# A change to a kernel

A Trainium2 kernel in raw Bass. Each change is traced through the code before it is run; then its result is given, and at the end why.

## The inputs

From the reference program:

~~~python
D_MODEL = 1024
BATCH = 1
SEQ = 256
DEPTH = 2
N_HEADS_MLA = 8
MLA_QK_NOPE = 64
MLA_QK_ROPE = 32
MLA_V = 64
MLA_Q_RANK = 768
MLA_KV_RANK = 256
MLA_QK = MLA_QK_NOPE + MLA_QK_ROPE
N_HEADS_SB = 8
SB_HEAD = 64
N_HEADS_MOBA = 8
MOBA_HEAD = 64
MOBA_BLOCK = 256
MOBA_TOPK = 3
MOBA_Q_CHUNK = 32
Q_BLOCK = 128
ROPE_THETA = 500000.0
PARTIAL_ROPE_DIM = MOBA_HEAD // 4
D_FF = 4 * D_MODEL
N_BRANCH = 3
EPS = 1e-6
NEG_INF = -1e30
W_MLA = N_HEADS_MLA * MLA_V
W_SB = N_HEADS_SB * SB_HEAD
W_MOBA = N_HEADS_MOBA * MOBA_HEAD
IN_SPLITS = (MLA_Q_RANK, MLA_KV_RANK, MLA_QK_ROPE, 3 * W_SB, 3 * W_MOBA, N_BRANCH * D_MODEL)
D_IN = sum(IN_SPLITS)
SPLIT_POINTS = [int(v) for v in np.cumsum(IN_SPLITS)[:-1]]
N_A_LAYERS = DEPTH // 2
N_B_LAYERS = DEPTH - N_A_LAYERS
N_DENSE = (DEPTH + 1) // 2
N_MOE = DEPTH // 2
ROPE_THETA_2 = 10000.0
LN_EPS = 1e-5
DN_ALPHA = (2.0 * DEPTH) ** 0.25
DN_BETA = (8.0 * DEPTH) ** -0.25
RET_HEADS = 4
RET_DK = D_MODEL // RET_HEADS
NSA_HEADS = 16
def setup_inputs(seed=0):
    out = dict(first_inputs(seed))
    for name, value in second_inputs(seed + 1).items():
        if name != "x":
            out[name + "_2"] = value
    return out
def setup_inputs(seed=0):
    import zlib
    import numpy as np
    out = dict(_drawn_inputs(seed))
    spreads = {}
    factors = {'norm1_g': 3.93,
     'q_norm_g': 8.0,
     'kv_norm_g': 8.0,
     'ret_gn_g_2': 17.796,
     'cmp_k_pe_2': 8.0,
     'cmp_k_w1_2': 2.858,
     'cmp_v_pe_2': 3.748}
    for name, (base, spread) in spreads.items():
        noise = np.random.default_rng([zlib.crc32(name.encode()), seed]).standard_normal(out[name].shape)
        drawn = base * np.exp(spread * noise) if base else spread * noise
        out[name] = __import__('jax').numpy.asarray(drawn.astype(out[name].dtype))
    for name, factor in factors.items():
        out[name] = (out[name] * factor).astype(out[name].dtype)
    return out
~~~

## The kernel

This version passes the check below. Parts that the changes do not touch are left out, as marked.

~~~python
from contextlib import ExitStack
import numpy as np
import concourse.bass as bass
from concourse import mybir
F32 = mybir.dt.float32
F32R = mybir.dt.float32r
BF16 = mybir.dt.bfloat16
I32 = mybir.dt.int32
ALU = mybir.AluOpType
ACT = mybir.ActivationFunctionType
AX = mybir.AxisListType.X
P = 128
S = 256
NT = S // P
D = 1024
DEPTH = 2
RING = 4
# ... lines 18 to 20 left out
UCOLS = 512
USIZE = UROWS * UCOLS
KB = D // P
# ... lines 24 to 31 left out
EPS, LN_EPS = 1e-6, 1e-5
NEG = -1e30
ALPHA = (2.0 * DEPTH) ** 0.25
RET_H, RET_DK, RET_DV = 4, 256, 512
RET_OUT = [(kg, n) for kg in range(6) for n in (1, 0)]
NSA_H, NSA_G = 16, 4
CMP_LEN, CMP_STRIDE, N_CMP, CMP_HID = 32, 16, 15, 256
# ... lines 39 to 44 stand in the diff
FIRST_LOADS = [m for n in (2, 0) for u in range(4) for m in (4 * n + u, 4 * n + 4 + u)]
def modulation_schedule():
    chunks, after, own = [(0, "b", i * 512, i * 512) for i in range(4)], [-2] * FIRST_MODS, [True] * FIRST_MODS
# ... lines 48 to 60 left out
MOD_CHUNKS, MOD_AFTER, MOD_OWN = modulation_schedule()
# ... lines 62 to 118 left out
class Counts:
# ... lines 120 to 122 left out
    def at(self, name, more=0):
        v = self.n.get(name, 0) + more
        for reg, stride in self.loops:
            if stride.get(name):
                v = reg * stride[name] + v
        return v
    def add(self, name, k=1):
        self.n[name] = self.n.get(name, 0) + k
# ... lines 131 to 152 left out
        unit = self.n["unit"] - 1
# ... lines 154 to 157 left out
    def parity(self, name):
        assert all(s.get(name, 0) % 2 == 0 for _, s in self.loops)
        return self.n.get(name, 0) % 2
# ... lines 161 to 168 left out
    before, loops = dict(c.n), c.loops
# ... lines 170 to 182 left out
def program(nc, a, consts, decays, out):
    ctx = ExitStack()
    with ctx:
# ... lines 186 to 203 left out
        gain_b = sb("gain_b", [P, D])
        att = sb("att", [P, 6144])
        rope_tab = sb("rope_tab", [P, NT, 2 * (16 + 8)])
        st = sb("st", [P, 160])
# ... lines 208 to 212 left out
        zero = sb("zero", [1, UCOLS], BF16)
        posi = sb("posi", [P, NT], I32)
        rounds = sb("rounds", [1, 1], I32)
        ps = ctx.enter_context(nc.psum_tensor("ps", [P, 8, 512], F32))
# ... lines 217 to 225 left out
        onehotT = [sb(f"onehotT{b}", [P, S], F32R) for b in range(2)]
        spare = sb("spare", [P, 3, USIZE])
        eh, el = (sb(f"out_{part}", [P, D], F32R)[:, :] for part in ("hi", "lo"))
        router_h, router_l = (sb(f"router_{part}", [P, KB, N_EXP], F32R)[:, :, :] for part in ("hi", "lo"))
        def k_(name):
            return const[:, CONST_AT[name][0]:CONST_AT[name][1]]
        ident = k_("ident")
# ... lines 233 to 236 left out
        unit_used = sem("unit_used")
# ... lines 238 to 240 left out
        t_ready = sem("t_ready")
        t_hi = sem("t_hi")
        t_lo = sem("t_lo")
# ... lines 244 to 248 left out
        act_ready = sem("act_ready")
# ... lines 250 to 254 left out
        comb_ready = sem("comb_ready")
        comb_free = sem("comb_free")
        gain_a_ready, gain_b_ready = sem("gain_a_ready"), sem("gain_b_ready")
        gain_a_used, gain_b_used = sem("gain_a_used"), sem("gain_b_used")
# ... lines 259 to 264 left out
        out_hi, out_lo = sem("out_hi"), sem("out_lo")
# ... lines 266 to 273 left out
        stored = sem("stored")
# ... lines 275 to 305 left out
        CW = NSA_G * N_CMP
# ... lines 307 to 315 left out
        router = mod_a[:, 512:576].rearrange("p (k n) -> p k n", k=KB)
# ... lines 317 to 322 left out
        CH = NH * N_CMP
# ... lines 324 to 327 left out
        NSA_GROUPS = [(s, kind, t, h0, n) for s in range(2) for kind in range(2) for t, h0, n in HEAD_GROUPS]
# ... lines 329 to 335 left out
        now = [route[:, 80:86], route[:, 86:92]]
# ... lines 337 to 343 left out
        def pe_program(pe, c):
# ... lines 345 to 351 left out
            def source(e):
                c.add("src")
                e.wait_ge(src_ready, c.at("src"))
            def unit(e, lhs, tiles, k0, banks, width, first, last, blocks=UROWS, at=0):
                slot, _ = c.slot()
# ... lines 357 to 373 left out
            def half_unit(e, lhs, t, ahead, k0, bank, width, first, last, blocks=UROWS, at=0):
                slot, _ = c.slot(ahead)
# ... lines 376 to 387 left out
            def by_tile(e, lhs, group, between={}, tell=False):
                for t in range(NT):
                    for i, (k0, banks, width, first, last, blocks, at) in enumerate(group):
# ... lines 391 to 397 left out
                        mm.then_inc(unit_used, 1)
# ... lines 399 to 401 left out
            def tile_turns(src, t):
                def piece(e):
                    source(e)
                    for b in range(0, KB, 4):
                        bank = 6 + c.parity("t")
                        e.wait_ge(t_lo, c.at("t", 1))
                        for j in range(4):
                            tr = e.transpose(ps[:, bank, j * P:(j + 1) * P], src(t, b + j), ident)
                        tr.then_inc(t_ready, 1)
                        c.add("t")
                return piece
            def from_turns(src, second):
                return {(0, 0): [lambda e: e.wait_ge(t_lo, c.at("t", 1))], (0, second): [turned],
# ... lines 415 to 430 left out
            def chunk(e, lhs, tiles, rows, width=UCOLS, k0=0):
                side = c.parity("chunk")
                e.wait_ge(evac_act, c.at("chunk", 1))
                e.wait_ge(evac_dve, c.at("chunk", 1))
                for i in range(units_of(rows)):
# ... lines 436 to 451 stand in the diff
                    e.wait_ge(t_lo, c.at("t", 1))
                    for j in range(2):
                        for t in range(tiles):
                            tr = e.transpose(ps[:, bank, (j * tiles + t) * P:(j * tiles + t + 1) * P],
                                             src(t, b + j), ident)
                    tr.then_inc(t_ready, 1)
                    c.add("t")
            def turned(e):
                e.wait_ge(t_lo, c.at("t", 2))
            def job(e, fill):
                side = c.parity("job")
                name, done = (("job_a", job_act), ("job_d", job_dve))[side]
                e.wait_ge(done, c.at(name, 1))
# ... lines 465 to 467 left out
            def side_job(e, fill):
                e.wait_ge(t_lo, c.at("t", 2))
# ... lines 470 to 474 left out
            def sum_modulation(e):
                n = c.n.get("mod", 0)
                e.wait_ge(t_lo, c.at("t", 2))
                e.wait_ge(job_dve, c.at("job_d", 1))
                e.wait_ge(mod_used, 4 * n + 4)
                e.matmul(ps[:, 7, :], k_("ones"), mod_sum[:, n % 2, :], start=True, stop=True).then_inc(mod_summed, 1)
                c.add("mod")
                c.add("job_d")
            def wide_turns(src, at, d, first, n=2):
                def piece(e):
                    for h in range(first, first + 2 * n, 2):
                        def fill(e, bank):
                            for j in range(2):
                                for t in range(NT):
                                    tr = e.transpose(ps[0:d, bank, (j * NT + t) * P:(j * NT + t + 1) * P],
# ... lines 490 to 514 left out
            def side_turns(g):
                def piece(e):
                    c.add("prob")
                    e.wait_ge(prob_ready, c.at("prob"))
                    for half in range(2):
                        def fill(e, bank):
                            for j in range(4):
                                at = (half * 4 + j) * P
                                tr = e.transpose(ps[:, bank, j * P:(j + 1) * P], side_p[g % 2][:, at:at + P], ident)
# ... lines 524 to 612 left out
            def own_turns(e, i):
                e.wait_ge(own_prob, i + 1)
                for half in range(2):
                    def fill(e, bank):
                        for j in range(4):
                            at = (half * 4 + j) * P
                            tr = e.transpose(ps[:, bank, j * P:(j + 1) * P], own_p[i % 2][:, at:at + P], ident)
# ... lines 620 to 775 left out
                def at(w, *pieces):
                    c.weave.setdefault(base + SIDE + w, []).extend(pieces)
# ... lines 778 to 868 left out
            def retention(e):
# ... lines 870 to 872 left out
                def at(i, *pieces):
                    c.weave.setdefault(i, []).extend(pieces)
                def wide_turn(base, b):
                    def fill(e, bank):
                        for j in range(2):
                            for t in range(NT):
                                tr = e.transpose(ps[:, bank, (j * NT + t) * P:(j * NT + t + 1) * P],
# ... lines 880 to 941 left out
            def sparse_attention(e):
                base, X = c.n.get("unit", 0), (xh, xl, P)
                def src(t, b):
                    return x[:, t, b * P:(b + 1) * P]
                def at(i, *pieces):
                    c.weave.setdefault(base + i, []).extend(pieces)
                def block_turns(w):
                    def piece(e):
# ... lines 950 to 954 left out
                        for g in range(0, NSA_G, 2):
                            def fill(e, bank):
                                for j in range(2):
                                    for t in range(NT):
                                        at = w * 512 + (g + j) * P
                                        tr = e.transpose(ps[:, bank, (j * NT + t) * P:(j * NT + t + 1) * P],
# ... lines 961 to 964 left out
                def hidden_turns(e):
                    for w in range(2):
                        def fill(e, bank):
                            for b in range(2):
                                tr = e.transpose(ps[:, bank, b * CW:(b + 1) * CW], cmp_hid[w][:, b * P:(b + 1) * P],
# ... lines 970 to 1013 left out
                source(e)
                turn(e, lambda t, b: work[:, t, b * P:(b + 1) * P], KB)
                turned(e)
# ... lines 1017 to 1026 stand in the diff
                        for part, r in ((xh, router_h), (xh, router_l), (xl, router_h)):
                            mm = e.matmul(ps[0:N_EXP, bank, 0:S], r[:, b, :], part[:, b, :],
                                          start=n == 0, stop=n == 3 * KB - 1)
                            n += 1
                    return mm
                job(e, fill)
                clear(e)
# ... lines 1034 to 1039 stand in the diff
                        e.matmul(ps[:, bank, 0:N_EXP], k_("earlier"), sel[:, t, :], start=True, stop=t == 0)
                        if t:
                            e.matmul(ps[:, bank, 0:N_EXP], k_("ones"), sel[:, 0, :], start=False, stop=True)
# ... lines 1043 to 1048 stand in the diff
                    def columns(half, part):
                        def fill(e, bank):
# ... lines 1051 to 1057 left out
                    def rows(t):
                        return lambda e: job(e, lambda e, bank: e.transpose(ps[:, bank, 0:P],
                                                                            onehot[b][:, t, :].bitcast(F32), ident))
                    return [columns(half, part) for half in range(2) for part in (xth, xtl)] + [rows(t) for t in range(NT)]
# ... lines 1062 to 1068 stand in the diff
                            w = slice(n * 512, (n + 1) * 512)
                            e.matmul(ps[:, 4 + n, :], onehotT[b][:, t * P:(t + 1) * P], eh[:, w], start=True, stop=False)
                            e.matmul(ps[:, 4 + n, :], onehotT[b][:, t * P:(t + 1) * P], el[:, w], start=False,
# ... lines 1072 to 1078 stand in the diff
                    before = {4 + i: [piece] for i, piece in enumerate(scatter(1 - b))}
                    before[7].append(lambda e: clear_sums(e, EXPERT))
# ... lines 1081 to 1083 left out
                    else:
# ... lines 1085 to 1088 left out
                        e.sem_inc(pe_tick, 1)
# ... lines 1090 to 1126 left out
            def first_sum(e, half, through, first):
                e.wait_ge(first_used, through)
                e.matmul(ps[:, 2 * half + 1, :], k_("ones"), mod_sum[:, half, :], start=first, stop=True).then_inc(mod_summed, 1)
# ... lines 1130 to 1146 left out
        def act_program(act, c):
            def split(e, ahead):
                slot, _ = c.slot(ahead)
# ... lines 1150 to 1157 left out
            def pass_units(e, n, pieces={}, first=0):
                for i in range(n):
                    split(e, LEAD)
                    c.add("unit")
                    for piece in c.passed():
                        piece(e)
                    for piece in pieces.get(first + i, ()):
                        piece(e)
# ... lines 1166 to 1218 left out
            def vec(e):
                c.add("vec")
                e.wait_ge(vec_ready, c.at("vec"))
# ... lines 1222 to 1378 left out
                def at(w, *pieces):
                    c.weave.setdefault(base + SIDE + w, []).extend(pieces)
# ... lines 1381 to 1460 left out
                def at(i, *pieces):
                    c.weave.setdefault(i, []).extend(pieces)
# ... lines 1463 to 1487 left out
            def sparse_attention(e):
                base = c.n.get("unit", 0)
                def at(i, *pieces):
                    c.weave.setdefault(base + i, []).extend(pieces)
                def twice_values(e):
                    e.drain()
                    e.wait_ge(evac_dve, c.at("chunk", 2))
                    for t in range(NT):
                        src = proj[:, t, 256:512].rearrange("p (g r d) -> p g r d", g=NSA_G, r=1)
                        e.activation(work[:, t, 512:1024].rearrange("p (g r d) -> p g r d", g=NSA_G, r=2),
                                     src.broadcast_to([P, NSA_G, 2, HD]), ACT.Copy).then_inc(key_ready, 1)
                def rounded(w):
                    def piece(e):
                        vec(e)
                        e.activation(flat_h[w], flat[w], ACT.Copy).then_inc(act_ready, 1)
                    return piece
                def gelu(w):
                    def piece(e):
                        e.wait_ge(unit_used, c.at("unit", RING - 1))
# ... lines 1507 to 1509 left out
                    return lambda e: jobs(e, own_head_turns(plain)[n:n + 2])
# ... lines 1511 to 1516 stand in the diff
                at(8, rounded(1))
# ... lines 1518 to 1520 left out
                at(24, heads(6))
# ... lines 1522 to 1527 stand in the diff
                        continue
                    side = c.parity("chunk")
                    c.add("chunk")
                    at_, through = NSA_COLUMNS[name], c.at("unit", RING)
                    def evacuate(e, side=side, at_=at_, through=through):
                        e.wait_ge(unit_used, through)
# ... lines 1534 to 1542 left out
            def shift_copy(w, g):
                def copy(e, bank):
                    src = ps[:, bank, :].rearrange("p (g s) -> p g s", g=2)
                    e.activation(kv_shift[w][0:HD, g:g + 2, :], src[0:HD], ACT.Copy)
                    return e.activation(kv_shift[w][HD:P, g:g + 2, 0:S - 1], src[HD:P, :, 1:S], ACT.Copy)
# ... lines 1548 to 1557 stand in the diff
                e.activation(rt[:, 0:16], rt[:, 0:16], ACT.Exp).then_inc(act_ready, 1)
                jobs(e, [plain(place[:, t, :], lambda bank: ps[:, bank, 0:16]) for t in range(NT)])
                vec(e)
# ... lines 1561 to 1567 stand in the diff
                    step(e, hidden_e[0], EXPERT, {} if last else gather_pieces(jobs, gather_jobs(plain, 1 - b)))
                    loop(e, c, D_FFE // 512 - 3, lambda e, s: step(e, hidden_e[0], EXPERT))
                    if not last:
                        step(e, hidden_e[0], EXPERT)
                    else:
# ... lines 1573 to 1578 stand in the diff
                    activate(e, EXPERT)
                    def two(e, i):
# ... lines 1581 to 1588 left out
            act.activation(c_col[:, :], st[:, 16:24], ACT.Silu).then_inc(act_ready, 1)
            vec(act)
            act.activation(st[:, 32:128], st[:, 32:128], ACT.Sin).then_inc(act_ready, 1)
# ... lines 1592 to 1595 left out
            act.activation(st[:, 8:10], st[:, 0:2], ACT.Sqrt, bias=k_("eps"), scale=1.0 / D).then_inc(act_ready, 1)
            for u in range(LEAD - 1):
                split(act, u)
            turn(act, xh, KB, by_tile=(0,))
            split(act, LEAD - 1)
            for l in range(DEPTH):
                layer(act, l)
            retention(act)
# ... lines 1604 to 1611 stand in the diff
            return {0: [of(0)], 1: [of(1)], 2: [of(2)], 3: [of(3)], 6: [of(4)], 7: [of(5)]}
        def gather_jobs(plain, b):
            out_ = []
            for half in range(2):
                for part in range(2):
# ... lines 1617 to 1634 left out
        vec_ready_last, last_root = sem("vec_ready_last"), sem("last_root")
        def dve_program(dve, c):
            def split(e, ahead):
                slot, _ = c.slot(ahead)
                src = expert_raw[c.expert_slot(ahead)[0]] if c.expert_slot(ahead) else raw[:, c.raw_slot(ahead)[0], :]
                e.wait_ge(split_hi, c.at("unit", ahead + 1))
                e.tensor_tensor(wlo[:, slot, :], src, whi[:, slot, :].bitcast(F32),
                                ALU.subtract).then_inc(split_lo, 1)
# ... lines 1643 to 1645 left out
            def add_modulation(e, m):
# ... lines 1647 to 1650 left out
                else:
                    r = RAW_OF_MOD[m]
                    w = raw[:, r % RING, :].rearrange("p (j n) -> p j n", j=UROWS)
                    e.wait_ge(raw_ready[r % RING], r // RING * 16 + 16)
# ... lines 1655 to 1664 left out
            def take_modulation(e):
                n = c.n.get("mod", 0)
                l, name, to, _ = MOD_CHUNKS[n]
# ... lines 1668 to 1672 left out
            def pass_units(e, n, pieces={}, first=0):
                for i in range(n):
                    split(e, LEAD)
                    c.add("unit")
                    for piece in c.passed():
                        piece(e)
                    for piece in pieces.get(first + i, ()):
                        piece(e)
# ... lines 1681 to 1732 left out
            def to_act(e):
                e.drain().then_inc(vec_ready, 1)
            def from_act(e):
                c.add("act")
                e.wait_ge(act_ready, c.at("act"))
            def to_pe(e):
                e.drain().then_inc(src_ready, 1)
# ... lines 1740 to 1746 left out
            def take_gain(e, which, loads=1):
                name, ready = (("ga", gain_a_ready), ("gb", gain_b_ready))[which]
                c.add(name, loads)
                e.wait_ge(ready, c.at(name) * 16)
# ... lines 1751 to 1765 left out
            def turn_first(e):
                turn(e, xh, xl, KB, by_tile=(0,))
# ... lines 1768 to 1883 left out
            def layer(e, l):
                base = c.n.get("unit", 0)
                def at(w, *pieces):
                    c.weave.setdefault(base + SIDE + w, []).extend(pieces)
# ... lines 1888 to 2016 left out
                def norm_by_tile(e, columns, scaled, normed):
# ... lines 2018 to 2028 left out
                    e.wait_ge(unit_used, c.at("unit", RING + 2))
# ... lines 2030 to 2036 left out
                def projected(t, n):
# ... lines 2038 to 2042 left out
                    if t:
                        e.sem_inc(evac_dve, 1)
                    if t and n:
                        e.sem_inc(bias_used[1], 1)
# ... lines 2047 to 2053 left out
                def from_mlp(e):
                    def columns(t, n):
# ... lines 2056 to 2059 left out
                        if t and n:
                            e.sem_inc(evac_dve, 1)
# ... lines 2062 to 2074 left out
                    if l + 1 == DEPTH:
                        e.sem_inc(gain_a_used, 1)
                    c.add("chunk")
                mlp(e, (yh, yl), D_FF, RELU2, from_mlp)
            def tile_done(e):
                c.add("tile")
                e.wait_ge(tile_used, c.at("tile"))
            def inverse_deviation(e, n, final=False):
                mv = st[:, 64:64 + 2 * n].rearrange("p (i k) -> p i k", k=2)
                e.tensor_scalar(st[:, 0:n], mv[:, :, 1], LN_EPS, None, ALU.add)
                if final:
                    e.drain().then_inc(vec_ready_last, 1)
                    e.wait_ge(last_root, 1)
                else:
                    to_act(e)
                    from_act(e)
                e.reciprocal(st[:, 16:16 + n], st[:, 8:8 + n])
                e.drain()
            def half_moments(e, h):
                e.drain()
# ... lines 2095 to 2115 stand in the diff
                e.drain()
                if t and n:
                    e.sem_inc(evac_dve, 1)
                e.bn_stats(st[:, 32 + 12 * t + 6 * n:38 + 12 * t + 6 * n], x[:, t, w])
            def tile_deviation(e, t):
                e.drain()
                e.bn_aggr(st[:, 64 + 2 * t:66 + 2 * t], st[:, 32 + 12 * t:44 + 12 * t])
                e.drain()
                e.tensor_scalar(st[:, t:t + 1], st[:, 65 + 2 * t:66 + 2 * t], LN_EPS, None, ALU.add)
                to_act(e)
            def normed_tile(e, t):
                e.scalar_tensor_tensor(x[:, t, :], x[:, t, :], st[:, 64 + 2 * t:65 + 2 * t], gain_a[:, :],
                                       ALU.subtract, ALU.mult)
# ... lines 2129 to 2134 stand in the diff
                take_gain(e, 1)
                for n in range(2):
                    if n not in done:
                        tile_done(e)
                        add_columns(e, 0, n, src(0, n))
                tile_deviation(e, 0)
                normed_tile(e, 0)
                if 0 not in done:
                    e.wait_ge(unit_used, c.at("unit", RING + units // 2 - 1))
                    add_columns(e, 1, 0, src(1, 0))
                pass_units(e, 1)
                turn_first(e)
                e.wait_ge(unit_used, c.at("unit", RING + units - 2))
                add_columns(e, 1, 1, src(1, 1))
                tile_deviation(e, 1)
                if units > 2:
                    pass_units(e, 1)
                normed_tile(e, 1)
                if units > 2:
                    pass_units(e, 1)
                c.add("chunk")
                e.sem_inc(gain_a_used, 1)
                e.sem_inc(gain_b_used, 1)
# ... lines 2158 to 2172 left out
                def at(i, *pieces):
                    c.weave.setdefault(i, []).extend(pieces)
# ... lines 2175 to 2258 left out
            def sparse_attention(e):
                base = c.n.get("unit", 0)
                def at(i, *pieces):
                    c.weave.setdefault(base + i, []).extend(pieces)
# ... lines 2263 to 2335 left out
                at(33, heads(0))
# ... lines 2337 to 2342 stand in the diff
                        continue
                    side = c.parity("chunk")
                    c.add("chunk")
                    at_, through = NSA_COLUMNS[name], c.at("unit", RING)
                    def evacuate(e, side=side, at_=at_, through=through):
# ... lines 2348 to 2350 left out
                        e.wait_ge(unit_used, through)
# ... lines 2352 to 2357 left out
                to_pe(e)
                turn(e, yh, yl, KB)
                def read(e, b):
                    return e.scalar_tensor_tensor(x[:, :, 0:512], x[:, :, 0:512], ALPHA, ps[:, b:b + 2, :], ALU.mult, ALU.add)
# ... lines 2362 to 2368 stand in the diff
                n = NH * N_CMP
# ... lines 2370 to 2399 left out
            def own_attention(e):
# ... lines 2401 to 2410 left out
                def output(i):
                    s, kind, t, _, _ = NSA_GROUPS[i]
# ... lines 2413 to 2427 left out
                for i in range(NSA_STEPS + 3):
# ... lines 2429 to 2438 left out
                        jobs(e, own_prob_turns(plain, i - 1))
# ... lines 2440 to 2455 stand in the diff
                for t in range(NT):
# ... lines 2457 to 2472 left out
                for t in range(NT):
# ... lines 2474 to 2479 stand in the diff
                e.drain()
                e.tensor_reduce(rt[:, 34:36], gate, AX, ALU.add)
                e.drain()
                e.reciprocal(rt[:, 36:38], rt[:, 34:36])
# ... lines 2484 to 2488 left out
                e.tensor_reduce(rt[:, 38:39], place[:, 0, N_EXP:2 * N_EXP], AX, ALU.max)
                e.drain()
# ... lines 2491 to 2497 stand in the diff
                e.sem_inc(rounds_ready, 1)
                n_rounds = 1 if e is SILENT else e.value_load(rounds[0:1, 0:1], min_val=1, max_val=2)
                def tokens_of(e, i, b):
                    at = bass.ds(i, 1)
                    e.tensor_copy(now[b][:, 0:2].rearrange("p (t o) -> p t o", o=1), place[:, :, at])
                    e.tensor_copy(now[b][:, 2:4].rearrange("p (t o) -> p t o", o=1), sel[:, :, at])
                    e.tensor_copy(now[b][:, 4:6].rearrange("p (t o) -> p t o", o=1), gate[:, :, at])
                    e.drain()
                    for t in range(NT):
                        e.tensor_scalar(onehot[b][:, t, :], k_("iota"), now[b][:, t:t + 1], now[b][:, 2 + t:3 + t],
# ... lines 2508 to 2517 stand in the diff
                            c.add("comb")
                            e.wait_ge(comb_ready, c.at("comb"))
                            w = slice(n * 512, (n + 1) * 512)
# ... lines 2521 to 2527 stand in the diff
                    pieces[8].append(lambda e: e.drain())
# ... lines 2529 to 2642 left out
            dve.drain().then_inc(gain_a_used, 1)
# ... lines 2644 to 2654 left out
                layer(dve, l)
            retention(dve)
# ... lines 2657 to 2665 stand in the diff
            def load(e, src):
                slot, _ = c.raw_slot()
# ... lines 2668 to 2682 left out
            def buffer_free(e, r):
# ... lines 2684 to 2686 left out
                elif before >= 0:
                    e.wait_ge(split_lo, before - sum(o < before for o in MOD_OF_RAW) + 1 + RING)
            def ada_rows(m):
                l, _, _, first = MOD_CHUNKS[m // 4]
# ... lines 2691 to 2696 left out
            def load_modulation(e, m):
                r = RAW_OF_MOD[m]
                buffer_free(e, r)
                e.dma_start(raw[:, r % RING, :].rearrange("p (j n) -> p j n", j=UROWS),
                            ada_rows(m)).then_inc(raw_ready[r % RING], 16)
            def load_expert(e, src, first=False):
                at, _ = c.expert_slot()
                e.wait_ge(split_lo, c.at("unit", 1 if first else 1 + RING - EXPERT_RING))
# ... lines 2705 to 2788 left out
            sp.dma_start(const[:, 0:NFIRST], consts[:, 0:NFIRST]).then_inc(const_ready, 16)
# ... lines 2790 to 2793 left out
            for i, m in enumerate(FIRST_LOADS):
                sp.dma_start(first_raw[m].rearrange("p (j n) -> p j n", j=UROWS), ada_rows(m)).then_inc(first_ready[m], 16)
                if i == 7:
                    sp.dma_start(x[:, :, :], a["x"].rearrange("o (t p) n -> p (o t) n", p=P)).then_inc(x_ready, 16)
            sp.wait_ge(raw_cleared, 1)
# ... lines 2799 to 2806 left out
            for name, i in NSA_UNITS:
# ... lines 2808 to 2814 left out
                load(sp, rows(w, i * UROWS * P)[:, :, first:first + width])
# ... lines 2816 to 2824 stand in the diff
            def after(e, used, name):
                c.add(name)
                e.wait_ge(used, c.at(name))
                e.sem_inc(pool_tick, 1)
            pool.memset(zero[:, :], 0.0).then_inc(zero_ready, 1)
            for s, n in ((split_lo, RING), (unit_used, RING), (evac_act, 2), (evac_dve, 2), (t_lo, 2), (job_act, 1),
                         (job_dve, 1), (comb_free, 2), (gain_a_used, 1), (gain_b_used, 1), (bias_used[1], 1), (bias_used[2], 1),
                         (mod_used, FIRST_MODS)):
                pool.sem_inc(s, n)
# ... lines 2834 to 2838 left out
            def layer(e, l):
                load_bias(e, l, 1)
                after(e, gain_b_used, "gb")
                e.dma_start(gain_b[:, 0:768], broadcast(a["q_norm_g"][l], 768)).then_inc(gain_b_ready, 16)
                e.dma_start(gain_b[:, 768:1024], broadcast(a["kv_norm_g"][l], 256)).then_inc(gain_b_ready, 16)
# ... lines 2844 to 2864 left out
            for i in range(4):
# ... lines 2866 to 2873 left out
                pool.dma_start(gain_b[:, :], broadcast(a["ln_b_2"][i // 2][i % 2], D)).then_inc(ready, 16)
# ... lines 2875 to 2882 left out
        extra_small = sem("extra_small")
        block = ctx.enter_context(nc.Block())
        @block.gpsimd
        def _(pool):
            pool_program(pool, Counts())
        @block.sync
        def _(sp):
            sp_program(sp, Counts())
        @block.tensor
        def _(pe):
            pe_program(pe, Counts())
        @block.scalar
        def _(act):
            act_program(act, Counts())
        @block.vector
        def _(dve):
# ... lines 2899 to 2917 left out
~~~

## The check

Each version is built for the chip and then run in the instruction-level simulator with its race detector on. The run must end, and the outputs must be finite and agree with the reference within bounds. A version can fail by a data race, a semaphore race, a deadlock, NaN or inf, wrong values, a read of memory that it has not written, or a refusal by the build. The simulator fills memory that was never written with NaN and refuses most reads of bytes that still belong to an earlier tile.

## Change 1, to the kernel above

~~~diff
--- before.py
+++ after.py
@@ -39,6 +39,7 @@
 D_FF2, N_EXP, D_FFE = 2816, 8, 3584
 RELU2, SWIGLU, EXPERT = (512, 4, 1, 2), (256, 4, 2, 2), (512, 8, 1, 1)
 CAP = 128
+IDLE = (14, 4, 8)
 ATT_UNITS, FF_UNITS = 88, 64
 SIDE = 24
 FIRST_MODS = 16
@@ -436,16 +437,6 @@
                     unit(e, lhs, tiles, k0 + i * UROWS, (2 * side, 2 * side + 1), width, i == 0,
                          i == units_of(rows) - 1)
                 c.add("chunk")
-            def turn_tiles(e, src, blocks):
-                for t in range(NT):
-                    source(e)
-                    for b in range(0, blocks, 4):
-                        bank = 6 + c.parity("t")
-                        e.wait_ge(t_lo, c.at("t", 1))
-                        for j in range(4):
-                            tr = e.transpose(ps[:, bank, j * P:(j + 1) * P], src(t, b + j), ident)
-                        tr.then_inc(t_ready, 1)
-                        c.add("t")
             def turn(e, src, blocks, tiles=NT):
                 for b in range(0, blocks, 2):
                     bank = 6 + c.parity("t")
@@ -1017,10 +1008,16 @@
                 chunk(e, (yh, yl, P), NT, D)
                 last_chunk(e, (yh, yl, P))
             def experts(e):
-                turn_tiles(e, lambda t, b: x[:, t, b * P:(b + 1) * P], KB)
+                def src(t, b):
+                    return x[:, t, b * P:(b + 1) * P]
+                def idle(n):
+                    for _ in range(n):
+                        e.matmul(ps[:, 5, :], zero[0:1, 0:P], zero[0:1, :], start=True, stop=True)
+                tile_turns(src, 0)(e)
+                idle(IDLE[0])
+                tile_turns(src, 1)(e)
                 turned(e)
                 clear(e)
-                source(e)
                 def fill(e, bank):
                     n = 0
                     for b in range(KB):
@@ -1034,6 +1031,7 @@
                 for t in range(NT):
                     job(e, lambda e, bank: e.transpose(ps[:, bank, 0:N_EXP], logitT[:, t * P:(t + 1) * P],
                                                        ident[0:N_EXP, 0:N_EXP]))
+                idle(IDLE[1])
                 source(e)
                 for t in range(NT):
                     def fill(e, bank):
@@ -1043,6 +1041,7 @@
                         e.matmul(ps[:, bank, N_EXP:2 * N_EXP], k_("ones"), sel[:, 0, :], start=True, stop=False)
                         return e.matmul(ps[:, bank, N_EXP:2 * N_EXP], k_("ones"), sel[:, 1, :], start=False, stop=True)
                     job(e, fill)
+                idle(IDLE[2])
                 source(e)
                 n_rounds = 1 if e is SILENT else e.value_load(rounds[0:1, 0:1], min_val=1, max_val=2)
                 def gather(b):
@@ -1062,7 +1061,7 @@
                 def scatter(b):
                     def part(t, n):
                         def piece(e):
-                            if t == 0 and n == 0:
+                            if t == 0:
                                 c.add("out")
                                 e.wait_ge(out_lo, c.at("out"))
                             e.wait_ge(comb_free, c.at("comb", 1))
@@ -1072,7 +1071,7 @@
                                      stop=True).then_inc(comb_ready, 1)
                             c.add("comb")
                         return piece
-                    return [part(t, n) for t in range(NT) for n in range(2)]
+                    return [part(t, n) for n in range(2) for t in range(NT)]
                 def one_expert(e, b, last=False):
                     now_, next_ = (tuple(gathered[b]) + (P,), tuple(gathered[1 - b]) + (P,))
                     hid = tuple(hidden_e) + (P,)
@@ -1511,6 +1510,9 @@
                 def sigmoids(e, b):
                     e.activation(nsa_gate[:, 0, :], ps[:, b, 0:48], ACT.Sigmoid)
                     return e.activation(nsa_gate[:, 1, :], ps[:, b + 1, 0:48], ACT.Sigmoid)
+                def router_rounded(e):
+                    e.wait_ge(extra_small, 80)
+                    e.activation(router_h, router, ACT.Copy).then_inc(act_ready, 1)
                 at(4, twice_values)
                 at(6, lambda e: jobs(e, [shift_copy(1, 0), None]))
                 at(7, lambda e: jobs(e, [shift_copy(0, 0), None]))
@@ -1522,6 +1524,7 @@
                 at(33, heads(0))
                 at(36, gelu(0))
                 at(38, heads(2), lambda e: jobs(e, hidden_heads(plain)))
+                at(30, router_rounded)
                 for name, i in NSA_UNITS:
                     pass_units(e, 1, {0: [turn_second]} if name == "kv0" and i == 0 else {})
                     if name in ("v", "k") or i < 3:
@@ -1548,10 +1551,8 @@
                 return copy
             def experts(e):
                 turn_second(e)
-                vec(e)
-                e.activation(router_h, router, ACT.Copy).then_inc(act_ready, 1)
-                vec(e)
                 e.activation(xth, x[:, :, :], ACT.Copy).then_inc(act_ready, 1)
+                e.activation(st[:, 30:31], k_("eps"), ACT.Exp)
                 jobs(e, [plain(logitT, lambda bank: ps[0:N_EXP, bank, 0:S])]
                      + [plain(logit[:, t, :], lambda bank: ps[:, bank, 0:N_EXP]) for t in range(NT)])
                 vec(e)
@@ -1561,7 +1562,8 @@
                 n_rounds = 1 if e is SILENT else e.value_load(rounds[0:1, 0:1], min_val=1, max_val=2)
                 def output(e):
                     e.wait_ge(unit_used, c.at("unit", RING))
-                    e.activation(eh, ps[:, 2:4, :].rearrange("p b n -> p (b n)"), ACT.Copy).then_inc(out_hi, 1)
+                    for n in range(2):
+                        e.activation(eh[:, n * 512:(n + 1) * 512], ps[:, 2 + n, :], ACT.Copy).then_inc(out_hi, 1)
                 def one_expert(e, b, last=False):
                     output(e)
                     step(e, hidden_e[0], EXPERT)
@@ -1573,6 +1575,7 @@
                         turn(e, hidden_e[0], 4, 1)
                         pass_units(e, 4)
                 def one_round(e, r):
+                    e.activation(st[:, 30:31], k_("eps"), ACT.Silu)
                     jobs(e, gather_jobs(plain, 0))
                     pass_units(e, 8)
                     c.add("chunk")
@@ -1604,8 +1607,9 @@
             mlp(act, yh, D_FF2, SWIGLU, lambda e: layer_norm_roots(e, 2))
             sparse_attention(act)
             experts(act)
-            act.wait_ge(vec_ready_last, 1)
-            act.activation(st[:, 8:10], st[:, 0:2], ACT.Sqrt).then_inc(last_root, 1)
+            for t in range(NT):
+                act.wait_ge(vec_ready_last, t + 1)
+                act.activation(st[:, 8 + t:9 + t], st[:, t:t + 1], ACT.Sqrt).then_inc(last_root, 1)
         def gather_pieces(jobs, copies):
             def of(n):
                 return lambda e: jobs(e, copies[n:n + 1])
@@ -2095,21 +2099,29 @@
                 for t in range(NT):
                     e.bn_stats(st[:, 32 + 12 * t + 6 * h:38 + 12 * t + 6 * h], x[:, t, h * 512:(h + 1) * 512])
             def last_layer_norm(e):
-                half_moments(e, 1)
-                e.drain()
                 for t in range(NT):
+                    e.drain()
+                    for h in range(2):
+                        e.bn_stats(st[:, 32 + 12 * t + 6 * h:38 + 12 * t + 6 * h], x[:, t, h * 512:(h + 1) * 512])
+                    e.drain()
                     e.bn_aggr(st[:, 64 + 2 * t:66 + 2 * t], st[:, 32 + 12 * t:44 + 12 * t])
-                e.drain()
-                inverse_deviation(e, NT, True)
+                    e.drain()
+                    e.tensor_scalar(st[:, t:t + 1], st[:, 65 + 2 * t:66 + 2 * t], LN_EPS, None, ALU.add)
+                    e.drain().then_inc(vec_ready_last, 1)
                 e.wait_ge(last_gain, 32)
                 for t in range(NT):
                     e.scalar_tensor_tensor(x[:, t, :], x[:, t, :], st[:, 64 + 2 * t:65 + 2 * t], gain_a[:, :],
                                            ALU.subtract, ALU.mult)
+                    if t == 0:
+                        for u in range(NT):
+                            e.wait_ge(last_root, u + 1)
+                            e.reciprocal(st[:, 16 + u:17 + u], st[:, 8 + u:9 + u])
                     e.drain()
-                    e.scalar_tensor_tensor(x[:, t, :], x[:, t, :], st[:, 16 + t:17 + t], gain_b[:, :], ALU.mult, ALU.add)
-                    to_pe(e)
-                e.sem_inc(gain_a_used, 1)
-                e.sem_inc(gain_b_used, 1)
+                    for h in range(2):
+                        v = x[:, t, h * 512:(h + 1) * 512]
+                        e.scalar_tensor_tensor(v, v, st[:, 16 + t:17 + t], gain_b[:, h * 512:(h + 1) * 512], ALU.mult, ALU.add)
+                        if t or h:
+                            e.drain().then_inc(x_done, 1)
             def add_columns(e, t, n, src):
                 w = slice(n * 512, (n + 1) * 512)
                 e.scalar_tensor_tensor(x[:, t, w], x[:, t, w], ALPHA, src, ALU.mult, ALU.add)
@@ -2129,6 +2141,22 @@
                 tile_inverse(e, t)
                 e.scalar_tensor_tensor(x[:, t, :], x[:, t, :], st[:, 16 + t:17 + t], gain_b[:, :], ALU.mult, ALU.add)
                 to_pe(e)
+            def layer_norm_ahead_of_experts(e, units, src):
+                pass_units(e, 1)
+                take_gain(e, 0)
+                take_gain(e, 1)
+                tile_done(e)
+                add_columns(e, 0, 1, src(0, 1))
+                tile_deviation(e, 0)
+                normed_tile(e, 0)
+                e.wait_ge(unit_used, c.at("unit", RING + units - 1))
+                add_columns(e, 1, 1, src(1, 1))
+                tile_deviation(e, 1)
+                turn_first(e)
+                normed_tile(e, 1)
+                c.add("chunk")
+                e.sem_inc(gain_a_used, 1)
+                e.sem_inc(gain_b_used, 1)
             def layer_norm_by_tile(e, units, src, done=()):
                 pass_units(e, 1)
                 take_gain(e, 0)
@@ -2337,6 +2365,10 @@
                 at(34, rope_heads_of_tiles(1024, True))
                 at(35, twice(key_twice[1], 1024))
                 at(38, heads(2), lambda e: jobs(e, [None, value_heads]))
+                def router_remainder(e):
+                    from_act(e)
+                    e.tensor_tensor(router_l, router, router_h.bitcast(F32), ALU.subtract)
+                at(31, router_remainder)
                 for name, i in NSA_UNITS:
                     pass_units(e, 1, {0: [turn_second]} if name == "kv0" and i == 0 else {})
                     if name in ("v", "k") or i < 3:
@@ -2362,7 +2394,7 @@
                 chunk(e, D, read)
                 half_moments(e, 0)
                 side = c.parity("chunk")
-                layer_norm_by_tile(e, 4, lambda t, n: ps[:, 2 * side + t, :], done=(0,))
+                layer_norm_ahead_of_experts(e, 4, lambda t, n: ps[:, 2 * side + t, :])
             def cmp_scores(e):
                 c.add("score")
                 e.wait_ge(score_ready, c.at("score"))
@@ -2440,16 +2472,13 @@
                     if i > 2 and (i - 3) % 3 != 1:
                         output(i - 3)
             def experts(e):
+                pass_units(e, 1)
                 turn_second(e)
-                e.wait_ge(extra_small, 80)
-                to_act(e)
-                from_act(e)
-                e.tensor_tensor(router_l, router, router_h.bitcast(F32), ALU.subtract)
-                e.drain()
-                to_act(e)
+                pass_units(e, 1)
                 from_act(e)
                 e.tensor_tensor(xtl, x[:, :, :], xth.bitcast(F32), ALU.subtract)
-                to_pe(e)
+                e.drain()
+                e.tensor_scalar(x[:, :, :], x[:, :, :], ALPHA, None, ALU.mult)
                 jobs(e, [plain(logitT, lambda bank: ps[0:N_EXP, bank, 0:S])]
                      + [plain(logit[:, t, :], lambda bank: ps[:, bank, 0:N_EXP]) for t in range(NT)])
                 act_copied(e)
@@ -2474,6 +2503,7 @@
                     e.tensor_scalar(rt[:, t * 8:(t + 1) * 8], logit[:, t, :], rt[:, 32 + t:33 + t], None, ALU.subtract)
                 e.drain().then_inc(src_ready, 1)
                 to_act(e)
+                pass_units(e, 1)
                 from_act(e)
                 ex = rt[:, 0:16].rearrange("p (t e) -> p t e", t=NT)
                 e.tensor_tensor(gate, ex, sel, ALU.mult)
@@ -2491,7 +2521,6 @@
                 e.tensor_scalar(rt[:, 39:40], rt[:, 38:39], float(CAP), 1.0, ALU.is_gt, ALU.add)
                 e.drain()
                 e.tensor_copy(rounds[0:1, 0:1], rt[0:1, 39:40])
-                e.tensor_scalar(x[:, :, :], x[:, :, :], ALPHA, None, ALU.mult)
                 e.drain()
                 to_pe(e)
                 to_act(e)
@@ -2508,10 +2537,11 @@
                                         ALU.is_equal, ALU.mult)
                     to_pe(e)
                 def output(e):
-                    c.add("out")
-                    e.wait_ge(out_hi, c.at("out"))
-                    e.tensor_tensor(el, ps[:, 2:4, :].rearrange("p b n -> p (b n)"), eh.bitcast(F32),
-                                    ALU.subtract).then_inc(out_lo, 1)
+                    for n in range(2):
+                        w = slice(n * 512, (n + 1) * 512)
+                        c.add("out")
+                        e.wait_ge(out_hi, c.at("out"))
+                        e.tensor_tensor(el[:, w], ps[:, 2 + n, :], eh[:, w].bitcast(F32), ALU.subtract).then_inc(out_lo, 1)
                 def add_output(b):
                     def part(t, n):
                         def piece(e):
@@ -2521,7 +2551,7 @@
                             e.scalar_tensor_tensor(x[:, t, w], ps[:, 4 + n, :], now[b][:, 4 + t:5 + t], x[:, t, w],
                                                    ALU.mult, ALU.add).then_inc(comb_free, 1)
                         return piece
-                    return [part(t, n) for t in range(NT) for n in range(2)]
+                    return [part(t, n) for n in range(2) for t in range(NT)]
                 def one_expert(e, i, b, last=False):
                     output(e)
                     pieces = {5 + n: [piece] for n, piece in enumerate(add_output(1 - b))}
@@ -2657,9 +2687,7 @@
             mlp(dve, (yh, yl), D_FF2, SWIGLU, lambda e: layer_norm_by_tile(e, 2, mlp_sum))
             sparse_attention(dve)
             experts(dve)
-            half_moments(dve, 0)
             last_layer_norm(dve)
-            dve.sem_inc(x_done, 1)
         extra_used, rounds_ready = sem("extra_used"), sem("rounds_ready")
         last_gain, x_done = sem("last_gain"), sem("x_done")
         def sp_program(sp, c):
@@ -2816,9 +2844,13 @@
             for n in range(2):
                 columns(sp, a["nsa_w_out_2"][0], D, n * 512)
             experts(sp)
+            rows_out = out.rearrange("o (t p) n -> p (o t) n", p=P)
             sp.wait_ge(x_done, 1)
-            sp.dma_start(out.rearrange("o (t p) n -> p (o t) n", p=P), x[:, :, :]).then_inc(stored, 16)
-            sp.wait_ge(stored, 16)
+            sp.dma_start(rows_out[:, 0, :], x[:, 0, :]).then_inc(stored, 16)
+            for h in range(2):
+                sp.wait_ge(x_done, 2 + h)
+                sp.dma_start(rows_out[:, 1, h * 512:(h + 1) * 512], x[:, 1, h * 512:(h + 1) * 512]).then_inc(stored, 16)
+            sp.wait_ge(stored, 48)
         def pool_program(pool, c):
             def broadcast(v, n):
                 return v.rearrange("(o n) -> o n", o=1).broadcast_to([P, n])
~~~

### Trace

1. Hunks in order.
   - `IDLE = (14, 4, 8)` is added and `turn_tiles` is removed.
   - PE `experts`: `tile_turns` per tile, idle matmuls into bank 5, one `source(e)` removed.
   - PE `scatter`: the `out_lo` wait moves to `t == 0`, and the order becomes n outer, t inner.
   - ACT sparse: `router_rounded` at 30. ACT `experts`: two `vec` and the router copy removed, Exp and Silu into `st[:, 30:31]`, `eh` written in halves.
   - ACT end: a root per tile on `last_root`.
   - DVE: `last_layer_norm` per tile with `x_done`, `layer_norm_ahead_of_experts`, `router_remainder` at 31.
   - DVE `experts`: ALPHA scaling earlier, three single `pass_units`, `el` in halves, `add_output` order changed, end calls trimmed.
   - SP: three stores of `out`.

2. Idle matmuls. Does anyone still read bank 5? `chunk` uses `(2 * side, 2 * side + 1)`, so banks 0 to 3. `turn` uses `6 + c.parity("t")`. The bank line of `job` is left out, but `turned(e)` precedes the jobs and `sum_modulation` waits for `job_dve` before writing bank 7, which points to 6 and 7. Attention readers of bank 5, if any, precede the out projection. `zero` is a one-row BF16 tensor memset by Pool, used as `zero[0:1, 0:P]` against `zero[0:1, :]`: K = 1, 128 by 512, one bank of output. Legal, and it ends before the first scatter in PE order. No fault found here.

3. Handshake counts. PE loses one `source(e)` and DVE loses the `to_pe(e)` after `xtl`. ACT loses two `vec(e)` and DVE two `to_act(e)`. `act_ready` still gets two increments (router copy, `xth`) against two `from_act`. The counts balance.

4. Router. `router_rounded` waits `extra_small` for 80, then increments `act_ready`; `router_remainder` waits for it before reading `router` and `router_h`. PE sees `router_l` through later drained `to_pe` signals. Whether all five small loads can arrive by unit 30 lies in left-out Pool lines, so nothing is concluded from that.

5. Early scaling of `x`. Could PE or ACT still be reading the unscaled `x`? `turn_second` on DVE evacuates the tile-1 transposes, whose read of `x` is then over. The ACT read finishes with `act_ready`, taken by `from_act(e)`. The DVE subtraction is followed by `e.drain()`. Closed.

6. Halved output. ACT increments `out_hi` twice per expert; DVE takes `out` twice and increments `out_lo` twice; PE takes `out` at (t0,n0) and at (t0,n1), also twice. The first scatter needs only columns 0 to 511 of `eh` and `el`, matching the first `out_lo`. `clear_sums` is appended to `before[7]`, after the piece at 6 took the second `out_lo`, so banks 2 and 3 have been read by then. ACT reading bank 3 while DVE reads bank 2 touches different banks. Closed.

7. Scatter order against its buffers. PE runs `e.wait_ge(comb_free, c.at("comb", 1))`, writes `ps[:, 4 + n, :]`, increments `comb_ready`, then `c.add("comb")`. Pool starts `comb_free` at 2 and DVE adds 1 after each read. For combination k the wait is `comb_free >= k + 1`, that is, at least k - 1 DVE reads finished. So one earlier combination may still be unread.
   - Old order (t0,n0), (t0,n1), (t1,n0), (t1,n1): banks 4, 5, 4, 5. The write at k reuses the bank of k - 2. At k = 2 the wait for 3 proves read 0 done, and at k = 3 the wait for 4 proves read 1 done. Safe.
   - New order (t0,n0), (t1,n0), (t0,n1), (t1,n1): banks 4, 4, 5, 5.
   - k = 0: wait for 1, bank 4, fine.
   - k = 1: wait for 2, met by the initial value alone. The write goes to bank 4, which DVE must still read for k = 0.
   - k = 2: wait for 3, one read done, bank 5, fine.
   - k = 3: wait for 4, two reads done (0 and 1). The write goes to bank 5, but read 2 is not proved done.
   - Next expert, k = 4: wait for 5, reads 0 to 2 done, bank 4 last read at 1, fine; k = 5 repeats the fault.

8. Does another wait close the gap at k = 1? The `out_lo` wait is skipped because t is 1, and it would cover DVE only through the `el` writes, which precede the k = 0 read. PE runs the k = 0 piece after unit 4 and the k = 1 piece after unit 5. Between them lies unit 5, needing the DVE split of unit 5. DVE splits `LEAD` units ahead, so that split is issued before its `pieces[5]`, where `add_output` k = 0 runs. The `unit_used` increments run from PE to DVE, the other direction. Nothing makes PE wait for the k = 0 read. The DVE order was changed to match PE, so each `comb_ready` names the proper (t, n), but matching order frees no bank.

9. Consequence. DVE's `scalar_tensor_tensor` reads bank 4 across 128 partitions while PE may write the same bank with `start=True`. The Trainium skill's "PSUM — Partial Sum Buffer" page says two engines on one bank and quadrant at once raise `PSUM_COLLISION`, with no arbitration. Tile 0's update could also receive tile 1's rows.

10. Last layer norm. `vec_ready_last` reaches 1, 2 and ACT waits `t + 1`; `last_root` reaches 1, 2 and DVE waits `u + 1`. A drain separates `st[:, 16:18]` from its use. `x_done` goes to 1 after the whole of tile 0, then 2 and 3 for tile 1's halves; SP waits 1, 2, 3, and `stored` totals 48. These agree.

11. `st[:, 30:31]`: the printed DVE ranges, 0 to 17 and 32 up, miss column 30, and nothing shown reads it. Between ACT and DVE it closes on the printed lines.

12. Weighing. The handshakes and final stores agree. The fault is the two-deep `comb_free` credit, kept while two consecutive combinations now share a bank. The unordered pair exists at k = 1 and k = 3 of every expert whose output is scattered. The race detector is expected to report PE's write against DVE's read of bank 4 before any output comparison.

Verdict before the run: it fails with a data race (chance of passing: 5 in 100).

### Result

The version failed with a data race.

~~~text
PsumBankConflict: PSUM bank conflict (core 0): DVE READ(ps) and the earlier PE WRITE(ps) both use PSUM bank 4, partitions 0-31, and nothing orders them: the earlier instruction is PE instruction #7873 and engine DVE is only synchronized with PE instructions through #7865.
Prior Instruction I-11208 :  PE Matmult out=[dt.float32@ps_set+2048:[[4096, 128], [1, 512]]] in=[dt.float32r@out_lo_set:[[1024, 128], [1, 512]], dt.float32r@onehotT1_set+128:[[256, 128], [1, 128]]] start_tensor_calc=False stop_tensor_calc=True tile_size=(128, 128) tile_position=(0, 0)  update:S[comb_ready]++1
Current Instruction I-21490 : DVE TensorScalarPtr wait:S[comb_ready]>=R[DVE_tmp_21487] out=[dt.float32@x_set:[[2048, 128], [1, 512]]] in=[dt.float32@ps_set+2048:[[4096, 128], [1, 512]], dt.float32@att_set+2138:[[6144, 128], [1, 1]], dt.float32@x_set:[[2048, 128], [1, 512]]] op0=AluOpType.mult reverse0=False op1=AluOpType.add reverse1=False apply_transpose=False is_tensor_scalar_addr=False is_scalar_tensor_tensor=True is_tensor_tensor_scan=False negate_second_output=False  update:S[comb_free]++1
~~~

## Trying a fix

Step 7 found this fault. PE #7873 is the k = 1 write (onehotT1 offset 128: t = 1; out_lo offset 0) into bank 4; DVE, ordered only through #7865, performs the k = 0 read (x offset 0). Indexing the bank by t restores alternation on both engines.

~~~diff
--- before.py
+++ after.py
@@ -1067,6 +1067,6 @@
                             e.wait_ge(comb_free, c.at("comb", 1))
                             w = slice(n * 512, (n + 1) * 512)
-                            e.matmul(ps[:, 4 + n, :], onehotT[b][:, t * P:(t + 1) * P], eh[:, w], start=True, stop=False)
-                            e.matmul(ps[:, 4 + n, :], onehotT[b][:, t * P:(t + 1) * P], el[:, w], start=False,
+                            e.matmul(ps[:, 4 + t, :], onehotT[b][:, t * P:(t + 1) * P], eh[:, w], start=True, stop=False)
+                            e.matmul(ps[:, 4 + t, :], onehotT[b][:, t * P:(t + 1) * P], el[:, w], start=False,
                                      stop=True).then_inc(comb_ready, 1)
                             c.add("comb")
@@ -2549,5 +2549,5 @@
                             e.wait_ge(comb_ready, c.at("comb"))
                             w = slice(n * 512, (n + 1) * 512)
-                            e.scalar_tensor_tensor(x[:, t, w], ps[:, 4 + n, :], now[b][:, 4 + t:5 + t], x[:, t, w],
+                            e.scalar_tensor_tensor(x[:, t, w], ps[:, 4 + t, :], now[b][:, 4 + t:5 + t], x[:, t, w],
                                                    ALU.mult, ALU.add).then_inc(comb_free, 1)
                         return piece
~~~

The order (t0,n0), (t1,n0), (t0,n1), (t1,n1) now uses banks 4, 5, 4, 5, so the two initial credits of comb_free cover two different banks and the wait for k + 1 proves the read of k - 2 finished. Every semaphore count stays as it was, and both engines still name the same bank. What remains is a fault hidden later, in the halved output across experts and rounds or in the final norm and stores, whose printed counts agree. Chance of passing: 88 in 100.

The patched version passed the check.

The pass confirms that banks 4 and 5 alternate again under the unchanged credit of two, in the simulator; the patched version was not run on a chip. The patch cures the fault: it adds no wait and gives up nothing of the change, since the scatter still finishes both tiles of one column half first. The k = 3 pair in bank 5, which the message did not report, is mended by the same lines.

## Why change 1 failed

Two credits of `comb_free` protect two banks only while consecutive combinations alternate between them; this rule comes from the code. Before the change the order (t0,n0), (t0,n1), (t1,n0), (t1,n1) supplied that alternation through `4 + n`.

The Trainium skill's "PSUM — Partial Sum Buffer" page says a colliding read mostly gets wrong data. On a chip this version could therefore end in `PSUM_COLLISION` whenever the write and the read overlap; it was not run there.

The trace in hindsight. The forecast was right. Steps 7 and 8 decided it, and both hold: the first finds k = 1 and k = 3 unprotected, the second finds no cover in the skipped `out_lo` wait or the unit waits. The message confirms the k = 1 pair. Steps 2, 4, 5 and 11 lean on left-out lines. The patched version keeps the idle matmuls, early scaling and split stores, and its pass settles those doubts for the simulator only.

To carry over. When a loop order changes around a counted semaphore, list the PSUM bank of each successive write beside the number of reads its wait proves. By itself, a credit of two protects two banks only while consecutive uses alternate between them.
